# A change to a kernel

A Trainium2 kernel in raw Bass. Each change is traced through the code before it is run; then its result is given, and at the end why.

## The inputs

From the reference program:

~~~python
D_MODEL = 1024
BATCH = 1
SEQ = 512
DEPTH = 1
MEM_LEN = 256
HG_HEADS = 4
HG_KEY_DIM = 128
HG_VAL_DIM = 128
HG_KW = HG_HEADS * HG_KEY_DIM
HG_VW = HG_HEADS * HG_VAL_DIM
HG_CHUNK = 64
ATT_Q_HEADS = 8
ATT_KV_HEADS = 2
ATT_GROUP = ATT_Q_HEADS // ATT_KV_HEADS
ATT_HEAD_DIM = 64
ATT_QW = ATT_Q_HEADS * ATT_HEAD_DIM
ATT_KVW = ATT_KV_HEADS * ATT_HEAD_DIM
WINDOW = 128
ATT_BLOCK = 128
ROPE_THETA = 500000.0
ROT_DIM = ATT_HEAD_DIM // 4
MEM_HEADS = 4
MEM_HEAD_DIM = D_MODEL // MEM_HEADS
D_FF = 2816
CONV_WIDTH = 3
NORM_EPS = 1e-6
IN_SPLITS = (HG_KW, HG_KW, HG_KW, HG_VW, HG_VW, ATT_QW, ATT_KVW, ATT_KVW, D_MODEL, D_MODEL)
IN_COLS = sum(IN_SPLITS)
SPLIT_IDX = [int(c) for c in np.cumsum(IN_SPLITS)[:-1]]
DEPTH_2 = 2
N_EVEN = (DEPTH_2 + 1) // 2
N_ODD = DEPTH_2 // 2
POOL_WINDOWS = (2, 4, 8, 16)
POOL_GROUPS = len(POOL_WINDOWS)
POOL_DIM = D_MODEL // 2
POOL_GROUP_DIM = POOL_DIM // POOL_GROUPS
MLA_HEADS = 8
QK_NOPE_DIM = D_MODEL // 16
Q_BLOCK = 128
def setup_inputs(seed=0):
    out = dict(first_inputs(seed))
    for name, value in second_inputs(seed + 1).items():
        if name != "x":
            out[name + "_2"] = value
    return out
def setup_inputs(seed=0):
    import zlib
    import numpy as np
    out = dict(_drawn_inputs(seed))
    spreads = {}
    factors = {'norm_mix': 3.517,
     'hg_norm': 5.359,
     'attn_sink': 64.0,
     'norm_mem': 8.0,
     'norm_mem_kv': 8.0,
     'norm_ffn': 2.682,
     'conv_b': 7.71,
     'a_q_a_norm_2': 8.0,
     'a_kv_a_norm_2': 5.766,
     'a_q_head_norm_2': 8.0,
     'a_k_head_norm_2': 8.0,
     'ffn2_norm_2': 7.688,
     'a_pool_scale_2': 7.448}
    for name, (base, spread) in spreads.items():
        noise = np.random.default_rng([zlib.crc32(name.encode()), seed]).standard_normal(out[name].shape)
        drawn = base * np.exp(spread * noise) if base else spread * noise
        out[name] = __import__('jax').numpy.asarray(drawn.astype(out[name].dtype))
    for name, factor in factors.items():
        out[name] = (out[name] * factor).astype(out[name].dtype)
    return out
~~~

## The kernel

This version passes the check below. Parts that the changes do not touch are left out, as marked.

~~~python
from contextlib import ExitStack
import numpy as np
import concourse.bass as bass
from concourse import mybir
F32 = mybir.dt.float32
F32R = mybir.dt.float32r
U8 = mybir.dt.uint8
I32 = mybir.dt.int32
ALU = mybir.AluOpType
ACT = mybir.ActivationFunctionType
AX = mybir.AxisListType
P = 128
S = 512
D = 1024
# ... lines 15 to 17 left out
FT = FF // P
# ... lines 19 to 23 left out
MEM_HEADS, MEM_D = 4, 256
MLA_HEADS, MLA_NOPE, MLA_ROPE, MLA_V = 8, 64, 32, 64
MLA_QK = MLA_NOPE + MLA_ROPE
# ... lines 27 to 42 left out
C0, T0 = {}, {}
_c = _t = 0
for _name, _n, _m in PHASES:
    C0[_name], T0[_name] = _c, _t
# ... lines 47 to 53 left out
for _name, _n in [("norm_mix", 8), ("norm_mem", 8), ("norm_mem_kv", 8), ("norm_ffn", 8), ("final_norm", 8),
                  ("ffn1_0", 8), ("ffn1_1", 8), ("mix_0", 8), ("mix_1", 8), ("ffn2_0", 8), ("ffn2_1", 8),
                  ("hg_norm", 4), ("conv_b", 22), ("conv_w0", 22), ("conv_w1", 22), ("conv_w2", 22),
                  ("q_a_norm", 3), ("kv_a_norm", 2), ("q_head", 1), ("k_head", 1), ("k_rope", 1), ("eps_qk", 1), ("pool_scale", 4),
                  ("cc_w0", 8), ("cc_w1", 8), ("cc_w2", 8), ("sink", 8), ("lb0", 8), ("lb1", 8),
                  ("inv_freq", 1), ("rot_sign", 1), ("eps", 1), ("eps_sq", 1), ("both", 8), ("root", 8)]:
    COL[_name] = _at
    _at += _n
NPAR = _at
# ... lines 63 to 69 stand in the diff
def row(tensor, i):
    if isinstance(i, int):
        return tensor[:, i, :]
# ... lines 73 to 77 left out
def free(ap, offset, dims):
    return bass.AP(tensor=ap.tensor, offset=ap.offset + offset, ap=[ap.ap[0]] + dims)
def build(nc, stream, x_in, mem_in, pos_in, par_in, const_in, out):
    ctx = ExitStack()
    with ctx:
        TILE = 4 * S
# ... lines 84 to 88 left out
        def place(name, offset, shape, dt=F32):
            return nc.alloc_sbuf_tensor_at(name, shape, dt, offset=offset)
        H_AT, XH_AT, XL_AT = take(KT * TILE), take(KT * TILE), take(KT * TILE)
        W_AT = [take(4 * CW) for _ in range(6)]
        HID = take(2 * FT * TILE)
        TMP = take(2 * 4 * (S + 8) + 2 * TILE)
# ... lines 95 to 112 left out
        ROPE = take(2 * TILE)
# ... lines 114 to 170 left out
        pm_hi = place("pm_hi", TMP, [P, 2, S], F32R)
        pm_lo = place("pm_lo", TMP + 2 * TILE, [P, 2, S], F32R)
        mo_hi = place("mo_hi", hid(28), [P, KT, S], F32R)
        mo_lo = place("mo_lo", hid(36), [P, KT, S], F32R)
        PAD = 8
        u_p = place("u_p", hid(0), [P, 4, PAD + S])
        lat = place("lat", hid(5), [P, 6, S])
        lat_hi = place("lat_hi", hid(11), [P, 5, S], F32R)
        lat_lo = place("lat_lo", hid(16), [P, 5, S], F32R)
        lat_q2 = place("lat_q2", hid(21), [P, 5, S])
        lat_r = place("lat_r", hid(29), [P, 2, S])
# ... lines 182 to 188 stand in the diff
        causal, twice, sel = pc2[:, 0:P], pc2[:, P:2 * P], pc2[:, 2 * P:2 * P + 224]
        rope = place("rope", ROPE, [P, S])
        ident_r, causal_r = place("ident_r", ROPE + TILE, [P, P], F32R), place("causal_r", ROPE + TILE + 4 * P, [P, P], F32R)
        cat_hi = [place("cat_hi0", hid(36), [P, 4, S], F32R), place("cat_hi1", hid(20), [P, 4, S], F32R)]
        cat_lo = [place("cat_lo0", hid(40), [P, 4, S], F32R), place("cat_lo1", hid(25), [P, 4, S], F32R)]
        q_h = place("q_h", XH_AT, [P, MLA_HEADS, S])
        k_h = place("k_h", XL_AT, [P, MLA_HEADS, S])
        hd_q = [place(f"hd_q{e}", hid(tile), [P, S]) for e, tile in enumerate((34, 35, 8, 9))]
        hd_r, rq = sq, rstd[:, 0:4 * MLA_HEADS]
# ... lines 198 to 207 left out
        ps = nc.alloc_psum_tensor("ps", [P, 8, S], F32)
# ... lines 209 to 211 left out
        hi_ready, lo_ready = sem("hi_ready"), sem("lo_ready")
        chunk_done = sem("chunk_done")
        acc_evac = sem("acc_evac")
# ... lines 215 to 247 left out
        rope2_landed, lat_sq, lat_stat, lat_std, lat_recip, lat_n, lat_hi_ready, lat_ready = (
            sem("rope2_landed"), sem("lat_sq"), sem("lat_stat"), sem("lat_std"), sem("lat_recip"), sem("lat_n"), sem("lat_hi_ready"), sem("lat_ready"))
        u_pad, pool_step, pl_hi_ready, pl_ready, mla_tile, cat0_hi, cat0_ready = (
            sem("u_pad"), sem("pool_step"), sem("pl_hi_ready"), sem("pl_ready"), sem("mla_tile"), sem("cat0_hi"), sem("cat0_ready"))
        mla_const, t5_ready, kr_sum, kr_copied = sem("mla_const"), sem("t5_ready"), sem("kr_sum"), sem("kr_copied")
        hd_sq, hd_stat, hd_std, hd_rstd = sem("hd_sq"), sem("hd_stat"), sem("hd_std"), sem("hd_rstd")
# ... lines 254 to 261 left out
        def pc(name, i, n=1):
            k = COL[name] + i
            return par[:, k:k + n] if isinstance(k, int) else par[:, bass.ds(k, n)]
        def cc(name, n):
            return const_in[:, CCOL[name]:CCOL[name] + n]
        UPS = {f"up{i}": i for i in range(5)}
        FOLLOWED = {
            "mix_out": "norm_mem", "mem_o": "norm_ffn", "down0": "both", "down1": "mix_0",
            "a_out": "ffn2_0", "down2": "ffn1_1", "down3": "mix_1", "c_out": "ffn2_1", "down4": None}
        SCALE = {"mix_out": 1.0, "mem_o": 1.0, "down0": 1.0, "down1": 0.5, "a_out": 1.0, "down2": 0.5, "down3": 0.5,
# ... lines 272 to 279 left out
        def mla_done(engine, i):
            if i in MLA_LAST:
                engine.wait_ge(chunk_done, C0["mla"] + MLA_LAST.index(i) + 1)
            else:
                engine.wait_ge(mla_tile, i + 1 - sum(m < i for m in MLA_LAST))
# ... lines 285 to 290 left out
        WINDOW_BANKS = [[2, 3, 4], [0, 1, 5]]
# ... lines 292 to 315 left out
        def _(sp):
            def load(c, slot):
                src = stream[c] if isinstance(c, int) else stream[bass.ds(c, 1)].rearrange("a p n -> p (a n)")
# ... lines 319 to 337 left out
        def _(act):
            def split_hi(c):
                n, reg = c
                if isinstance(reg, int) and n + reg >= CHUNKS:
                    return
                slot = n % 2
                act.wait_ge(landed[slot], reg * 8 + 16 * (n // 2 + slot))
                if n >= 2:
                    act.wait_ge(chunk_done, reg + (n - 1))
                act.activation(w_hi[slot][:, :], stage[slot][:, :], ACT.Copy).then_inc(hi_ready, 1)
# ... lines 348 to 350 left out
            def residual(name):
                r0, t0, c0 = XR0[name], T0[name], C0[name]
                gain = FOLLOWED[name]
                per = 6 if name.startswith("down") else 2
                def step(it):
                    for pair in range(2):
                        for k in range(per // 2):
                            split_hi((c0 + 2 + pair * (per // 2) + k, it * per))
                        for e in range(2):
                            m = 2 * pair + e
                            if gain:
                                act.wait_ge(acc_evac, it * 4 + t0 + m + 1)
                                act.activation(row(x_hi, it * 4 + m), row(h, it * 4 + m), ACT.Copy,
                                               scale=pc(gain, it * 4 + m)).then_inc(x_hi_ready, 1)
                            if name == "down0":
                                act.wait_ge(both_ss, past(it * 4 + m))
                                act.activation(sq_b[:, e, :], row(h, it * 4 + m), ACT.Square,
                                               scale=pc("root", it * 4 + m)).then_inc(both_sq, 1)
# ... lines 369 to 373 left out
            def up(name):
                c0, t0, f0, conv = C0[name], T0[name], FT * UPS[name], name == "up0"
# ... lines 376 to 483 left out
            def exponentials(v):
                j, p = v // 2, v % 2
                act.wait_ge(wa_max, 2 * v + 2)
                for n in range(BLK):
                    b, c = WINDOW_AT[n]
                    w = len(WINDOW_OF[n]) * P
                    act.activation(w_s[p][:, b, c:c + w], ps[:, WINDOW_BANKS[p][b], c:c + w], ACT.Exp,
                                   bias=small[:, 4 * p + n:4 * p + n + 1], accum_out=small[:, 8 + 4 * p + n:9 + 4 * p + n])
                act.activation(small[:, 16 + 4 * p:20 + 4 * p], small[:, 4 * p:4 * p + 4], ACT.Exp,
                               bias=pc("sink", j + 4 * p)).then_inc(wa_exp, 1)
            def turned(v):
                p = v % 2
                act.wait_ge(wa_turned, v + 1)
                act.activation(w_pT[p][:, 2, :], ps[:, WINDOW_BANKS[p][2], :], ACT.Copy).then_inc(wa_pT_act, 1)
            def out_hi(j):
                act.wait_ge(wa_back, j + 1)
                act.activation(att_hi[:, j, :], ps[:, 7, :], ACT.Copy).then_inc(wa_hi, 1)
# ... lines 501 to 504 left out
            act.activation(va[:, :, :], ps[:, 7, :].rearrange("p (a n) -> p a n", a=BLK), ACT.Copy).then_inc(va_ready, 1)
# ... lines 506 to 514 left out
            def mem_rounded(a, b):
                for k in range(a, b):
                    act.wait_ge(mem_n, k + 1)
                    act.activation(mem_hi[:, k, :], mem_t[:, k % 2, :], ACT.Copy).then_inc(mem_hi_ready, 1)
            c0 = C0["merge"]
            for j in range(4):
                split_hi((c0 + 2 + j, 0))
                for e in range(2):
                    act.wait_ge(mrg_sum, 2 * j + e + 1)
                    act.activation(mrg_hi[:, 2 * j + e, :], gates(j)[1][:, e, :], ACT.Copy).then_inc(mrg_hi_ready, 1)
# ... lines 525 to 528 left out
            act.activation(mem_r, ps[:, 5, 0:MEM], ACT.Sqrt, bias=pc("eps", 0), scale=1.0 / D).then_inc(mem_std, 1)
            mem_rounded(0, KT)
            residual("mix_out")
            def mem_chunks(name, to):
                c0, t0, n0 = C0[name], T0[name], 0 if name == "mem_k" else 4
                def step(it):
                    for j in range(2):
# ... lines 536 to 538 left out
                        act.activation(to(it * 2 + j), ps[:, b:b + 2, 0:MEM], ACT.Copy).then_inc(mem_kv, 1)
# ... lines 540 to 544 left out
            def q_rounded(u):
# ... lines 546 to 548 left out
                act.activation(qm_hi[u % 2][:, :, :], qm[:, :, :], ACT.Copy).then_inc(qm_hi_ready, 1)
            def exponentials(u):
                e = u % 2
                act.wait_ge(ma_max, u * 2 + 2)
                for n in range(BLK):
                    ins = act.activation(m_p[e][:, n, :], ps[:, 4 + n // 2, (n % 2) * MEM:(n % 2 + 1) * MEM], ACT.Exp,
                                         bias=small[:, 4 * e + n:4 * e + n + 1], scale=MEM_D ** -0.5,
# ... lines 556 to 569 left out
            for u in range(MEM_HEADS):
                more = u + 1 < MEM_HEADS
                act.wait_ge(ma_turned, u + 1)
                act.activation(pm_hi[:, :, :], ps[:, 6:8, :], ACT.Copy).then_inc(pm_hi_ready, 1)
# ... lines 574 to 578 left out
                act.activation(mo_hi[:, 2 * u:2 * u + 2, :], ps[:, 6:8, :], ACT.Copy).then_inc(ma_hi, 1)
                if more:
                    divided(u + 1)
                if u + 2 < MEM_HEADS:
                    split_hi((c0 + 4 + u, 0))
# ... lines 584 to 588 left out
            act.activation(both_sum, ps[:, 5, :], ACT.Sqrt, bias=pc("eps_sq", 0), scale=1.0 / D).then_inc(std_ready, 1)
            up("up1")
            stat(NS0["renorm"])
            residual("down1")
# ... lines 593 to 599 stand in the diff
            split_hi((c0 + 3, 0))
            act.wait_ge(rope2_landed, 48)
            act.activation(ident_r[:, :], ident, ACT.Copy).then_inc(mla_const, 1)
            act.activation(causal_r[:, :], causal, ACT.Copy).then_inc(mla_const, 1)
            split_hi((c0 + 4, 0))
            def head_square(i):
                mla_done(act, 8 + i)
                act.wait_ge(hd_stat, 2 + i // 4)
                act.activation(hd_q[i % 4][:, :], ps[:, (t0 + 8 + i) % 4, :], ACT.Square).then_inc(hd_sq, 1)
# ... lines 609 to 612 left out
            act.activation(hd_q[1][:, :], lat[:, 5, :], ACT.Square).then_inc(hd_sq, 1)
            for i in (1, 0):
                act.wait_ge(lat_stat, 2 - i)
# ... lines 616 to 624 stand in the diff
                if i == 3:
                    act.wait_ge(hd_stat, 1)
# ... lines 627 to 644 stand in the diff
            act.wait_ge(hd_stat, 4)
            act.wait_ge(hd_rsplit, 1)
            act.activation(hd_r[:, :], ps[:, 5, :], ACT.Sqrt, bias=pc("eps_qk", 0)).then_inc(hd_std, 1)
            split_hi((c0 + 8, 0))
            def exponentials(v):
                e = v % 2
                act.wait_ge(la_max, 2 * v + 2)
                for n in range(BLK):
                    b, c = CAUSAL_AT[n + 1]
                    w = (n + 1) * P
                    ins = act.activation(l_p[e][:, b, c:c + w], ps[:, 3 * e + b, c:c + w], ACT.Exp, bias=small[:, 4 * e + n:4 * e + n + 1],
                                         scale=rq[:, 8 * n + v:8 * n + v + 1], accum_out=small[:, 8 + 4 * e + n:9 + 4 * e + n])
                ins.then_inc(la_exp, 1)
            def turned(v):
                e = v % 2
                act.wait_ge(la_turned, v + 1)
                act.activation(l_pT[e][:, 1, :], ps[:, 3 * e + 1, :], ACT.Copy).then_inc(la_pT_act, 1)
            def out_hi(pair):
# ... lines 663 to 668 stand in the diff
                    exponentials(v + 1)
                if v >= 3 and v % 2:
                    out_hi(v // 2 - 1)
                if 1 <= v < 5:
                    act.activation(cat_hi[0][:, v - 1, :], u_p[:, v - 1, PAD:PAD + S], ACT.Copy).then_inc(cat0_hi, 1)
                if v == 5:
                    split_hi((c0 + 9, 0))
            out_hi(3)
            residual("a_out")
            stat(NS0["a_out"])
# ... lines 679 to 685 left out
            def conv_mix(it):
                for j in range(2):
                    for k in range(3):
                        split_hi((c0 + 2 + 3 * j + k, it * 6))
                    for e in range(2):
                        act.wait_ge(cz_ready, it * 4 + 2 * j + e + 1)
                        act.activation(row(cc_hi, it * 4 + 2 * j + e), cv[:, e, :], ACT.Copy).then_inc(cc_hi_ready, 1)
# ... lines 693 to 698 left out
        def _(dve):
            for at_start in (rec_ready, mo_ready, mrg_ready, f_ready):
                dve.sem_inc(at_start, 1)
            def split_lo(c):
                n, reg = c
                if isinstance(reg, int) and n + reg >= CHUNKS:
                    return
                slot = n % 2
                dve.wait_ge(hi_ready, reg + (n + 1))
                dve.tensor_tensor(w_lo[slot][:, :], stage[slot][:, :], w_hi[slot][:, :].bitcast(F32),
                                  ALU.subtract).then_inc(lo_ready, 1)
# ... lines 710 to 713 left out
            def residual(name):
                r0, t0, c0, n0 = XR0[name], T0[name], C0[name], N0[name]
                gain, scale = FOLLOWED[name], SCALE[name]
                per = 6 if name.startswith("down") else 2
                def step(it):
                    for pair in range(2):
# ... lines 720 to 724 left out
                        for e in range(2):
# ... lines 726 to 729 left out
                            dve.scalar_tensor_tensor(hm, ps[:, (t0 + m) % 4, :], scale, hm, ALU.mult, ALU.add).then_inc(acc_evac, 1)
                        split_lo((last + 2, it * per))
                        for e in range(2):
                            m = 2 * pair + e
                            if gain:
                                dve.wait_ge(x_hi_ready, it * 4 + (r0 + m + 1))
                                dve.scalar_tensor_tensor(row(x_lo, it * 4 + m), row(h, it * 4 + m), pc(gain, it * 4 + m),
                                                         row(x_hi, it * 4 + m).bitcast(F32), ALU.mult, ALU.subtract).then_inc(x_ready, 1)
# ... lines 738 to 742 left out
            def up(name):
                c0, t0, f0, conv = C0[name], T0[name], FT * UPS[name], name == "up0"
                def step(it):
                    dve.wait_ge(chunk_done, it * 2 + (c0 + 1))
                    for e in range(2):
                        dve.tensor_tensor(gate_b[:, e, 1:1 + S], ps[:, (t0 + e) % 4, :], rstd[:, :], ALU.mult).then_inc(acc_evac, 1)
                    split_lo((c0 + 2, it * 2))
                    dve.wait_ge(f_ready, past(it * 2 + f0))
                    if conv:
                        for e in range(2):
                            f = it * 2 + e
                            g = gate_b[:, e, :]
                            dve.wait_ge(acc_evac, it * 4 + (t0 + e + 1))
                            dve.tensor_scalar(up_b[:, e, :], g[:, 1:1 + S], pc("conv_w1", f), pc("conv_b", f), ALU.mult, ALU.add).then_inc(conv_step, 1)
                            dve.wait_ge(conv_step, it * 6 + 3 * e + 1)
                            dve.scalar_tensor_tensor(up_b[:, e, :], g[:, 0:S], pc("conv_w0", f), up_b[:, e, :], ALU.mult, ALU.add).then_inc(conv_step, 1)
                            dve.wait_ge(conv_step, it * 6 + 3 * e + 2)
                            dve.scalar_tensor_tensor(up_b[:, e, :], g[:, 2:2 + S], pc("conv_w2", f), up_b[:, e, :], ALU.mult, ALU.add).then_inc(conv_step, 1)
                    dve.wait_ge(chunk_done, it * 2 + (c0 + 2))
                    for e in range(2):
                        if conv:
                            dve.wait_ge(silu_ready, it * 2 + (f0 + e + 1))
                        dve.tensor_tensor(up_b[:, e, :], ps[:, (t0 + 2 + e) % 4, :], rstd[:, :], ALU.mult).then_inc(acc_evac, 1)
# ... lines 766 to 802 left out
            c0, t0 = C0["qf"], T0["qf"]
# ... lines 804 to 869 left out
            def ls_heads(it):
# ... lines 871 to 904 left out
                for level in range(9):
                    for e in range(2):
                        a_diag = free(A[e][:, :, :], 0, [[S + P, BLK], [1, P]])
                        bank = 4 + 2 * e + level % 2
# ... lines 909 to 991 left out
            t0 = T0["kv_a"]
# ... lines 993 to 1026 left out
            c0, t0 = C0["merge"], T0["merge"]
# ... lines 1028 to 1054 left out
            def mem_chunks(name, to, hi):
                c0, t0, n0 = C0[name], T0[name], 0 if name == "mem_k" else 4
# ... lines 1057 to 1069 left out
            def q_normed(u):
# ... lines 1071 to 1074 left out
                dve.tensor_tensor(qm[:, :, :], ps[:, b:b + 2, :], free(rstd[:, :], 0, [[0, 2], [1, S]]), ALU.mult).then_inc(acc_evac, 2)
            def q_rest(u):
                dve.wait_ge(acc_evac, t2 + 2 * u + 2)
                dve.wait_ge(qm_hi_ready, u + 1)
                dve.tensor_tensor(qm_lo[u % 2][:, :, :], qm[:, :, :], qm_hi[u % 2][:, :, :].bitcast(F32), ALU.subtract).then_inc(qm_ready, 1)
# ... lines 1080 to 1096 left out
            for u in range(MEM_HEADS):
# ... lines 1098 to 1101 left out
                dve.tensor_tensor(pm_lo[:, :, :], ps[:, 6:8, :], pm_hi[:, :, :].bitcast(F32), ALU.subtract).then_inc(ma_pT, 1)
# ... lines 1103 to 1107 left out
                for d in range(2):
                    dve.tensor_tensor(mo_lo[:, 2 * u + d, :], ps[:, 6 + d, :], mo_hi[:, 2 * u + d, :].bitcast(F32),
                                      ALU.subtract).then_inc(mo_ready, 1)
# ... lines 1111 to 1128 left out
            c0, t0 = C0["a_in"], T0["a_in"]
            def a_in(j, split=True):
                dve.wait_ge(chunk_done, c0 + j + 1)
                for e in range(2):
                    i = 2 * j + e
                    target = lat[:, i, :] if i < 6 else u_p[:, i - 6, PAD:PAD + S]
                    dve.tensor_tensor(target, ps[:, (t0 + i) % 4, :], rstd[:, :], ALU.mult).then_inc(acc_evac, 1)
# ... lines 1136 to 1139 left out
            dve.wait_ge(rope2_landed, 48)
            dve.wait_ge(acc_evac, t0 + 6)
            dve.scalar_tensor_tensor(t5[:, :], lat[:, 5, :], pc("k_rope", 0), rope[:, :], ALU.mult, ALU.mult).then_inc(t5_ready, 1)
# ... lines 1143 to 1146 left out
            def lat_rest(n, i):
                dve.wait_ge(lat_hi_ready, n + 1)
                dve.tensor_tensor(lat_lo[:, i, :], lat[:, i, :], lat_hi[:, i, :].bitcast(F32), ALU.subtract).then_inc(lat_ready, 1)
# ... lines 1150 to 1156 left out
            lat_rest(0, 3)
            lat_rest(1, 4)
            dve.wait_ge(lat_recip, 2)
# ... lines 1160 to 1167 stand in the diff
                    dve.wait_ge(hd_sq, 2 + i)
                elif 8 <= i < 16:
# ... lines 1170 to 1176 stand in the diff
                    ins = dve.tensor_copy(v_mla[:, i - 4, :], src)
                elif i < 16:
                    ins = dve.scalar_tensor_tensor(q_h[:, i - 8, :], src, pc("q_head", 0), rope[:, :], ALU.mult, ALU.mult)
                else:
                    ins = dve.tensor_scalar(u_p[:, i - 16, PAD:PAD + S], src, pc("pool_scale", i - 16), None, ALU.mult)
                ins.then_inc(acc_evac, 1)
# ... lines 1183 to 1213 stand in the diff
                return (small[:, 56 + 4 * e:60 + 4 * e], small[:, 4 * e:4 * e + 4], small[:, 8 + 4 * e:12 + 4 * e],
                        small[:, 24 + 4 * e:28 + 4 * e])
            def maxima(v):
                e = v % 2
                mx, nm, _, _ = cols(e)
                for bank, blocks in enumerate(SCORE_BANKS):
                    dve.wait_ge(la_scores, 3 * v + bank + 1)
# ... lines 1221 to 1224 left out
                if v == 0:
                    dve.wait_ge(hd_rstd, 2)
                dve.wait_ge(la_max, 2 * v + 1)
                dve.scalar_tensor_tensor(nm, mx, -1.0, free(rq, v, [[MLA_HEADS, BLK]]), ALU.mult, ALU.mult).then_inc(la_max, 1)
# ... lines 1229 to 1239 left out
            def out_divided(v):
# ... lines 1241 to 1244 left out
                dve.tensor_tensor(o_t[v // 2 % 2][:, :, half:half + MLA_V], ps[:, 6, :].rearrange("p (a n) -> p a n", a=BLK)[:, :, half:half + MLA_V],
                                  free(rd, 0, [[1, BLK], [0, MLA_V]]), ALU.mult).then_inc(la_ot, 1)
            def out_lo(pair):
                dve.wait_ge(la_hi, pair + 1)
                dve.tensor_tensor(cat_lo[1][:, pair, :], ps[:, 7, :], cat_hi[1][:, pair, :].bitcast(F32), ALU.subtract).then_inc(cat1_ready, 1)
            maxima(0)
            maxima(1)
# ... lines 1252 to 1257 stand in the diff
                if v:
                    out_divided(v - 1)
                if v == 3:
                    split_lo((C0["mla"] + 3, 0))
                if v + 2 < MLA_HEADS:
# ... lines 1263 to 1265 left out
                if v == 6:
                    split_lo((C0["mla"] + 4, 0))
            out_divided(MLA_HEADS - 1)
# ... lines 1269 to 1279 left out
            def conv_taps(it, j):
                for e in range(2):
# ... lines 1282 to 1284 left out
                    dve.tensor_scalar(y, u[:, 2:2 + S], pc("cc_w2", f), None, ALU.mult).then_inc(cv_step, 1)
                    dve.wait_ge(cv_step, it * 12 + (6 * j + 3 * e + 1))
                    dve.scalar_tensor_tensor(y, u[:, 1:1 + S], pc("cc_w1", f), y, ALU.mult, ALU.add).then_inc(cv_step, 1)
                    dve.wait_ge(cv_step, it * 12 + (6 * j + 3 * e + 2))
                    dve.scalar_tensor_tensor(y, u[:, 0:S], pc("cc_w0", f), y, ALU.mult, ALU.add).then_inc(cv_step, 1)
            def conv_mix(it):
                for j in range(2):
# ... lines 1292 to 1299 left out
                    for e in range(2):
                        f = it * 4 + 2 * j + e
                        dve.wait_ge(cc_hi_ready, it * 4 + 2 * j + e + 1)
                        dve.tensor_tensor(row(cc_lo, f), cv[:, e, :], row(cc_hi, f).bitcast(F32), ALU.subtract).then_inc(cc_ready, 1)
# ... lines 1304 to 1309 left out
        def _(pool):
# ... lines 1311 to 1336 left out
            def up(name):
                t0, f0 = T0[name], FT * UPS[name]
                def step(it):
                    for e in range(2):
                        pool.wait_ge(silu_ready, it * 2 + (f0 + e + 1))
                        pool.wait_ge(acc_evac, it * 4 + (t0 + 2 + e + 1))
# ... lines 1343 to 1383 left out
            for m in range(KT):
                pool.tensor_scalar(h[:, m, :], h[:, m, :], pc("final_norm", m), None, ALU.mult).then_inc(renormed, 1)
# ... lines 1386 to 1391 left out
            pool.wait_ge(chunk_done, C0["a_in"])
            pool.memset(u_p[:, :, 0:PAD], 0.0)
# ... lines 1394 to 1399 stand in the diff
                    return u_p[:, g, cut]
                n = slice(g.start, g.stop) if i % 2 else slice(g.start + 3, g.stop + 3)
                return win[:, n, cut]
            for i in range(4):
                if i:
                    pool.wait_ge(pool_step, i)
                g = slice(i, 4)
                pool.tensor_tensor(window(i + 1, g), window(i, g), window(i, g, 1 << i), ALU.add).then_inc(pool_step, 1)
# ... lines 1408 to 1420 stand in the diff
            up("up3")
            sums("down3")
# ... lines 1423 to 1437 left out
        def _(pe):
# ... lines 1439 to 1447 left out
            def begin(c, t, n, reg_c=0, reg_t=0):
                pe.wait_ge(lo_ready, reg_c + (c + 1))
# ... lines 1450 to 1475 left out
            def linear(name, x, ready=None, n=None, before=None, width=S):
                c0, t0 = C0[name], T0[name]
# ... lines 1478 to 1489 left out
            def down(name):
                c0, t0, f0 = C0[name], T0[name], FT * UPS["up" + name[4:]]
                def pair(j, it):
                    t = t0 + 2 * j
                    for i in range(3):
                        c = c0 + 3 * j + i
                        pe.wait_ge(lo_ready, it * 6 + (c + 1))
# ... lines 1497 to 1510 left out
            def first(c):
                for k in range(KT):
                    if c == 0:
                        pe.wait_ge(x_ready, k + 1)
                    if k % 2 == 0:
                        pe.wait_ge(lo_ready if k == 6 else first_lo, c + 1 if k == 6 else 3 * c + k // 2 + 1)
# ... lines 1517 to 1539 left out
            def ls_heads(it):
# ... lines 1541 to 1544 left out
                for level in range(LEVELS):
                    w = 1 << (level - 1) if level else 0
                    for e in range(2):
                        bank = 4 + 2 * e + level % 2
# ... lines 1549 to 1619 left out
            def scores(v):
# ... lines 1621 to 1631 left out
                for b, blocks in enumerate(WINDOW_ORDER):
                    bank = WINDOW_BANKS[p][b]
# ... lines 1634 to 1807 left out
            pe.wait_ge(rope2_landed, 48)
# ... lines 1809 to 1812 left out
            pe.matmul(ps[:, 4, :], sel[:, 0:P], hd_q[1][:, :], start=True, stop=False).then_inc(hd_stat, 1)
            def key_sums():
                pe.wait_ge(hd_sq, 5)
                for g in range(4):
                    mm = pe.matmul(ps[32 * g:32 * g + 32, 4, :], sel[:, P:P + 32], hd_q[KEY_SQUARE[g]][:, :], start=False, stop=True)
                mm.then_inc(hd_stat, 1)
# ... lines 1819 to 1825 stand in the diff
            x_tiles(4, 4, KT)
            c, t = C0["mla"], T0["mla"]
# ... lines 1828 to 1834 stand in the diff
                    for k in range(2):
                        mm = products(ps[:, bank, :], w_at(chunk, k * S + i * P, P), (lat_hi[:, 3 + k, :], lat_lo[:, 3 + k, :]),
                                      k == 0, k == 1)
                elif i < 8:
                    b = i - 4
                    for k in range(2):
                        mm = products(ps[:, bank, :], (lat_hi[:, 3 + k, b * P:(b + 1) * P], lat_lo[:, 3 + k, b * P:(b + 1) * P]),
                                      w_at(chunk, 2 * S + k * S, S), k == 0, k == 1)
                elif i < 16:
                    if i == 8:
                        pe.wait_ge(lat_ready, 5)
                    for k in range(3):
                        mm = products(ps[:, bank, :], w_at(chunk, ((i - 8) % 5) * 3 * P + k * P, P), (lat_hi[:, k, :], lat_lo[:, k, :]),
                                      k == 0, k == 2)
                else:
                    pe.wait_ge(pl_ready, 4)
                    mm = products(ps[:, bank, :], w_at(chunk, 9 * P + (i - 16) * P, P), (pl_hi[:, i - 16, :], pl_lo[:, i - 16, :]), True, True)
                mm.then_inc(chunk_done if i in MLA_LAST else mla_tile, 1)
            def spread(v):
# ... lines 1854 to 1858 left out
                own = free(ident_r[:, :], 32 * (v // 2) + v % 2, [[0, P]])
                out_ap = ps[:, 6 + v % 2, :]
                pe.matmul(out_ap, own, hd_rhi[:, :], start=True, stop=False)
# ... lines 1862 to 1871 stand in the diff
                if i == 5:
# ... lines 1873 to 1882 stand in the diff
                mm = pe.transpose(ps[:, 6, n * P:(n + 1) * P], hd_r[:, n * P:(n + 1) * P], ident)
            mm.then_inc(rq_turned, 1)
            def scores(v):
                e = v % 2
                if v >= 2:
# ... lines 1888 to 1894 stand in the diff
                        w = (n + 1) * P
                        pe.matmul(ps[:, 3 * e + b, at_col:at_col + w], q_h[:, v, n * P:(n + 1) * P], k_h[:, v, 0:w], start=True, stop=False)
                        mm = pe.matmul(ps[:, 3 * e + b, at_col + n * P:at_col + w], ident_r[:, :], causal_r[:, :], start=False, stop=True)
# ... lines 1898 to 1908 left out
            def values(v):
                e = v % 2
                pe.wait_ge(la_pT, v + 1)
# ... lines 1912 to 1917 stand in the diff
                        at = at_col + (n - kb) * P
                        mm = pe.matmul(ps[:, 6, n * P + MLA_V * e:n * P + MLA_V * (e + 1)], l_pT[e][:, b, at:at + P],
# ... lines 1920 to 1928 left out
            def cat(k):
                return cat_hi[k // 4][:, k % 4, :], cat_lo[k // 4][:, k % 4, :]
# ... lines 1931 to 1938 stand in the diff
                    values(v - 1)
                if v == 6:
# ... lines 1941 to 1944 left out
                if v + 2 < MLA_HEADS:
# ... lines 1946 to 1948 left out
            values(MLA_HEADS - 1)
# ... lines 1950 to 1994 left out
def _stream(a):
# ... lines 1996 to 2010 left out
    for layer in range(2):
        out += _up(a["ffn1_w_gate_2"][layer], a["ffn1_w_up_2"][layer]) + _down(a["ffn1_w_down_2"][layer])
        if layer == 0:
            wi = a["a_w_in_2"][0]
            cut = POOL + Q_LORA + KV_LORA
            rope = np.zeros((D, P), np.float32)
# ... lines 2017 to 2033 left out
def _params(a):
    par = np.zeros((P, NPAR), np.float32)
    def put(name, cols):
        par[:cols.shape[0], COL[name]:COL[name] + cols.shape[1]] = cols
# ... lines 2038 to 2066 left out
def _constants():
    c = np.zeros((P, NCONST), np.float32)
    i, j = np.arange(P)[:, None], np.arange(P)[None, :]
    def put(name, a):
        c[:a.shape[0], CCOL[name]:CCOL[name] + a.shape[1]] = a
# ... lines 2072 to 2083 left out
    put("causal", np.where(j <= i, 0.0, NEG))
    put("twice", ((i >= MLA_NOPE) & (j >= MLA_NOPE) & (i % MLA_ROPE == j % MLA_ROPE)).astype(np.float32))
    sel = np.zeros((P, 224))
    for g in range(4):
        sel[MLA_NOPE:MLA_QK, 32 * g:32 * g + 2] = 1.0
    sel[:MLA_NOPE, P] = 1.0
    sel[MLA_NOPE:, P + 1] = 1.0
    sel[:MLA_QK, P + 32] = 1.0
    sel[:MLA_QK, P + 65] = 1.0
    put("sel", sel)
    freq = np.float32(10000.0) ** (-np.arange(0, MLA_ROPE, 2, dtype=np.float32) / np.float32(MLA_ROPE))
# ... lines 2095 to 2103 stand in the diff
    lv = np.arange(7)[None, :, None]
    return (((s >> lv) != (t >> lv)) & ((s >> (lv + 1)) == (t >> (lv + 1)))).astype(np.float32)
def kernel(**inputs):
# ... lines 2107 to 2109 left out
    arrays = {
        "stream": _stream(a),
        "x": np.ascontiguousarray(a["x"][0].T.reshape(KT, P, S).transpose(1, 0, 2)),
        "mem": np.ascontiguousarray(a["mem"][0].T.reshape(KT, P, MEM).transpose(1, 0, 2)),
# ... lines 2114 to 2124 left out
~~~

## The check

Each version is built for the chip and then run in the instruction-level simulator with its race detector on. The run must end, and the outputs must be finite and agree with the reference within bounds. A version can fail by a data race, a semaphore race, a deadlock, NaN or inf, wrong values, a read of memory that it has not written, or a refusal by the build. The simulator fills memory that was never written with NaN and refuses most reads of bytes that still belong to an earlier tile. The race detector takes semaphore waits and drains, with what follows from them, as order. Queue order serves between TensorE's matmuls and transposes, except in the row-tile case below; on another engine it does not order a compute instruction's write after an earlier compute instruction's read, whatever the distance. It also counts as data races, when nothing orders them, two engines on one PSUM bank and 32-partition quadrant, reads included; two matmuls from different row tiles of one tiling mode into one bank and quadrant; and two Pool instructions in which different Q7 cores both read or both write the same 16 partitions, the cores being counted from each operand's start partition. A wait on an engine's compute instruction covers its earlier compute instructions. Most reads of SBUF or PSUM bytes last written under another tensor's name are refused, padding included.

## Change 1, to the kernel above

~~~diff
--- before.py
+++ after.py
@@ -63,7 +63,7 @@
 CCOL = {}
 _at = 0
 for _name, _n in [("ident", P), ("ones", P), ("band", 384), ("perm1", P), ("causal", P), ("twice", P), ("sel", 224),
-                  ("rope", S), ("count", 4 * S), ("levels", 7 * P)]:
+                  ("rope", S), ("count", 4 * 16), ("levels", 7 * P)]:
     CCOL[_name] = _at
     _at += _n
 NCONST = _at
@@ -182,7 +182,7 @@
         pl_hi = place("pl_hi", hid(21), [P, 4, S], F32R)
         pl_lo = place("pl_lo", hid(25), [P, 4, S], F32R)
         win = place("win", hid(36), [P, 7, PAD + S])
-        cnt = place("cnt", TMP, [P, 4, S])
+        cnt = place("cnt", TMP, [P, 4, 16])
         v_mla = place("v_mla", hid(29), [P, BLK, MLA_HEADS * MLA_V])
         t5 = place("t5", hid(31), [P, S])
         pc2 = place("pc2", hid(33), [P, 2 * P + 224])
@@ -593,7 +593,7 @@
             act.wait_ge(chunk_done, C0["a_in"])
             act.dma_start(rope[:, :], cc("rope", S)).then_inc(rope2_landed, 16)
             act.dma_start(pc2[:, :], const_in[:, CCOL["causal"]:CCOL["causal"] + 2 * P + 224]).then_inc(rope2_landed, 16)
-            act.dma_start(cnt[:, :, :], cc("count", 4 * S).rearrange("p (a n) -> p a n", a=4)).then_inc(rope2_landed, 16)
+            act.dma_start(cnt[:, :, :], cc("count", 4 * 16).rearrange("p (a n) -> p a n", a=4)).then_inc(rope2_landed, 16)
             stat(NS0["down1"])
             c0, t0 = C0["a_in"], T0["mla"]
             split_hi((c0 + 2, 0))
@@ -616,9 +616,12 @@
                 act.activation(lat_r[:, i, :], ps[:, 5 + i, :], ACT.Sqrt, bias=pc("eps", 0),
                                scale=1.0 / (Q_LORA if i == 0 else KV_LORA)).then_inc(lat_std, 1)
             split_hi((c0 + 5, 0))
-            for n, i in enumerate((3, 4, 0, 1, 2)):
+            def lat_rounded(n, i):
                 act.wait_ge(lat_n, n + 1)
                 act.activation(lat_hi[:, i, :], lat[:, i, :], ACT.Copy).then_inc(lat_hi_ready, 1)
+            lat_rounded(0, 3)
+            lat_rounded(1, 4)
+            split_hi((c0 + 6, 0))
             for i in range(4):
                 mla_done(act, i)
                 src = ps[:, (t0 + i) % 4, :]
@@ -627,18 +630,21 @@
                 act.activation(hd_q[KEY_SQUARE[i]][:, :], src, ACT.Square)
                 act.activation(k_h[0:MLA_NOPE, 2 * i + 1, :], src[MLA_NOPE:2 * MLA_NOPE], ACT.Copy).then_inc(hd_sq, 1)
                 if i == 1:
-                    split_hi((c0 + 6, 0))
+                    for n in range(3):
+                        lat_rounded(2 + n, n)
             act.wait_ge(kr_sum, 1)
-            act.activation(k_h[MLA_NOPE:P, :, :], free(ps[MLA_NOPE:P, 5, :], 0, [[0, MLA_HEADS], [1, S]]), ACT.Copy).then_inc(kr_copied, 1)
-            act.wait_ge(hd_stat, 2)
-            act.activation(hd_r[:, :], ps[:, 4, :], ACT.Sqrt, bias=pc("eps", 0), scale=1.0 / MLA_QK).then_inc(hd_std, 1)
+            for e in range(2):
+                if e:
+                    act.wait_ge(hd_stat, 2)
+                    act.activation(hd_r[:, :], ps[:, 4, :], ACT.Sqrt, bias=pc("eps", 0), scale=1.0 / MLA_QK).then_inc(hd_std, 1)
+                act.activation(k_h[MLA_NOPE:P, 4 * e:4 * e + 4, :], free(ps[MLA_NOPE:P, 5, :], 0, [[0, 4], [1, S]]), ACT.Copy).then_inc(kr_copied, 1)
             split_hi((c0 + 7, 0))
             head_square(0)
             act.wait_ge(hd_rstd, 1)
             act.activation(hd_rhi[:, :], hd_r[:, :], ACT.Copy).then_inc(hd_rhi_ready, 1)
             for i in range(1, 8):
                 head_square(i)
-                if i == 6:
+                if i == 3:
                     for g in range(4):
                         act.wait_ge(pool_step, 8 + g + 1)
                         act.activation(pl_hi[:, g, :], u_p[:, g, PAD:PAD + S], ACT.Copy).then_inc(pl_hi_ready, 1)
@@ -663,6 +669,8 @@
                 act.wait_ge(la_back, pair + 1)
                 act.activation(cat_hi[1][:, pair, :], ps[:, 7, :], ACT.Copy).then_inc(la_hi, 1)
             exponentials(0)
+            mla_done(act, 18)
+            act.activation(u_p[:, 2, PAD:PAD + S], ps[:, 7, :], ACT.Copy, scale=pc("pool_scale", 2)).then_inc(acc_evac, 1)
             for v in range(MLA_HEADS):
                 turned(v)
                 if v + 1 < MLA_HEADS:
@@ -1160,8 +1168,7 @@
             for i in range(3):
                 lat_normed(2 + i, i)
             a_in(4, False)
-            for i in range(3):
-                lat_rest(2 + i, i)
+            split_lo((c0 + 6, 0))
             t0 = T0["mla"]
             def mla_evac(i):
                 if i < 4:
@@ -1170,7 +1177,7 @@
                     dve.wait_ge(hd_sq, i - 2)
                 else:
                     mla_done(dve, i)
-                src = ps[:, (t0 + i) % 4, :]
+                src = ps[:, (t0 + i) % 4 if i < 19 else 6, :]
                 if i < 4:
                     ins = dve.tensor_copy(k_h[0:MLA_NOPE, 2 * i, :], src[0:MLA_NOPE])
                 elif i < 8:
@@ -1183,31 +1190,37 @@
             def key_normed(v):
                 dve.wait_ge(la_spread, v + 1)
                 if v == 0:
-                    dve.wait_ge(kr_copied, 1)
+                    dve.wait_ge(kr_copied, 2)
                 dve.scalar_tensor_tensor(k_h[:, v, :], k_h[:, v, :], pc("k_head", 0), ps[:, 6 + v % 2, :], ALU.mult, ALU.mult).then_inc(la_norm, 1)
             for i in range(7):
                 mla_evac(i)
-                if i == 1:
-                    split_lo((c0 + 6, 0))
+                if i in (1, 2):
+                    for n in range(2 * i - 2, min(2 * i, 3)):
+                        lat_rest(2 + n, n)
             dve.wait_ge(hd_std, 1)
             dve.reciprocal(hd_r[:, :], hd_r[:, :]).then_inc(hd_rstd, 1)
             mla_evac(7)
-            split_lo((C0["mla"] + 2, 0))
-            mla_evac(8)
             dve.wait_ge(hd_rstd, 1)
             dve.wait_ge(hd_rhi_ready, 1)
             dve.tensor_tensor(hd_rlo[:, :], hd_r[:, :], hd_rhi[:, :].bitcast(F32), ALU.subtract).then_inc(hd_rsplit, 1)
+            mla_evac(8)
             mla_evac(9)
+            split_lo((C0["mla"] + 2, 0))
             for i in range(2, 8):
                 mla_evac(8 + i)
                 for v in SPREAD_AT[i]:
                     key_normed(v)
-                if i == 6:
+                if i == 2:
+                    dve.wait_ge(pool_step, 8)
+                    for g in range(4):
+                        u = u_p[:, g, PAD:PAD + S]
+                        dve.scalar_tensor_tensor(u, win[:, g if g % 2 == 0 else g + 3, PAD:PAD + S], 0.5 ** (g + 1), u, ALU.mult, ALU.subtract).then_inc(pool_step, 1)
+                if i == 4:
                     for g in range(4):
                         dve.wait_ge(pl_hi_ready, g + 1)
                         dve.tensor_tensor(pl_lo[:, g, :], u_p[:, g, PAD:PAD + S], pl_hi[:, g, :].bitcast(F32), ALU.subtract).then_inc(pl_ready, 1)
-            for i in range(16, 20):
-                mla_evac(i)
+            mla_evac(16)
+            mla_evac(17)
             dve.wait_ge(rq_turned, 1)
             dve.reciprocal(rq.rearrange("p (n m g) -> p n m g", n=BLK, m=2), free(ps[:, 6, :], 0, [[P, BLK], [1, 2], [32, 4]])).then_inc(hd_rstd, 1)
             def cols(e):
@@ -1252,6 +1265,8 @@
             for v in range(MLA_HEADS):
                 denominators(v)
                 turned(v)
+                if v == 0:
+                    mla_evac(19)
                 if 2 <= v < 6:
                     dve.wait_ge(cat0_hi, v - 1)
                     dve.tensor_tensor(cat_lo[0][:, v - 2, :], u_p[:, v - 2, PAD:PAD + S], cat_hi[0][:, v - 2, :].bitcast(F32), ALU.subtract).then_inc(cat0_ready, 1)
@@ -1394,6 +1409,7 @@
             pool.memset(win[:, :, 0:PAD], 0.0).then_inc(u_pad, 1)
             pool.wait_ge(u_pad, 1)
             pool.wait_ge(acc_evac, T0["a_in"] + 10)
+            pool.wait_ge(lo_ready, C0["mla"] + 2)
             def window(i, g, shift=0):
                 cut = slice(PAD - shift, PAD + S - shift)
                 if i == 0:
@@ -1408,13 +1424,8 @@
             pool.wait_ge(rope2_landed, 48)
             pool.wait_ge(pool_step, 4)
             for g in range(4):
-                b = window(g + 1, slice(g, g + 1))
+                b = window(g + 1, slice(g, g + 1))[:, :, 0:16]
                 pool.tensor_tensor(b, b, cnt[:, g:g + 1, :], ALU.mult).then_inc(pool_step, 1)
-            for g in range(4):
-                b = window(g + 1, slice(g, g + 1))
-                pool.wait_ge(pool_step, 4 + g + 1)
-                u = u_p[:, g:g + 1, PAD:PAD + S]
-                pool.tensor_tensor(u, b, u, ALU.subtract).then_inc(pool_step, 1)
             sums("a_out")
             up("up2")
             sums("down2")
@@ -1819,7 +1830,7 @@
             def query_sums(m):
                 pe.wait_ge(hd_sq, 9 + 4 * m)
                 if m == 0:
-                    pe.wait_ge(kr_copied, 1)
+                    pe.wait_ge(kr_copied, 2)
                 for g in range(4):
                     mm = pe.matmul(ps[32 * g:32 * g + 32, 5, :], sel[:, P + 32 + 32 * m:P + 64 + 32 * m], hd_q[g][:, :], start=(m == 0), stop=(m == 1))
                 mm.then_inc(hd_stat, 1)
@@ -1828,7 +1839,7 @@
             def mla_out(i):
                 chunk = c + sum(i > m for m in MLA_LAST)
                 begin(chunk, t + i, 1)
-                bank = (t + i) % 4
+                bank = (t + i) % 4 if i < 18 else 25 - i
                 if i < 4:
                     if i == 0:
                         pe.wait_ge(lat_ready, 2)
@@ -1862,10 +1873,10 @@
                 pe.matmul(out_ap, own, hd_rlo[:, :], start=False, stop=True).then_inc(la_spread, 1)
             for i in range(2):
                 mla_out(i)
-            for i in range(2, 6):
+            for i in range(2, 7):
                 mla_out(i)
             key_sums()
-            for i in range(6, 9):
+            for i in range(7, 9):
                 mla_out(i)
             for i in range(1, 8):
                 mla_out(8 + i)
@@ -1873,10 +1884,9 @@
                     query_sums(0)
                 for v in SPREAD_AT.get(i, []):
                     spread(v)
-            for i in range(16, 20):
-                mla_out(i)
-                if i == 17:
-                    query_sums(1)
+            mla_out(16)
+            query_sums(1)
+            mla_out(17)
             pe.wait_ge(la_norm, MLA_HEADS)
             pe.wait_ge(hd_std, 2)
             for n in range(BLK):
@@ -1888,7 +1898,7 @@
                     pe.wait_ge(la_pT, v - 1)
                     pe.wait_ge(la_pT_act, v - 1)
                 else:
-                    pe.wait_ge(acc_evac, T0["a_out"] - 1 + e)
+                    pe.wait_ge(acc_evac, T0["a_out"] - 2)
                 for blocks in SCORE_BANKS:
                     for n in blocks:
                         b, at_col = CAUSAL_AT[n + 1]
@@ -1912,6 +1922,8 @@
                 pe.wait_ge(la_pT_act, v + 1)
                 if v:
                     pe.wait_ge(la_ot, v)
+                else:
+                    pe.wait_ge(acc_evac, T0["a_out"])
                 for n in range(BLK):
                     for kb in range(n + 1):
                         b, at_col = CAUSAL_AT[BLK - kb]
@@ -1931,8 +1943,12 @@
             c, t = C0["a_out"], T0["a_out"]
             scores(0)
             scores(1)
+            mla_out(18)
             for v in range(MLA_HEADS):
                 turn(v)
+                if v == 0:
+                    pe.wait_ge(hd_rstd, 2)
+                    mla_out(19)
                 if v >= 3 and v % 2:
                     back(v // 2 - 1)
                 if v:
@@ -2095,9 +2111,9 @@
     ang = np.arange(S, dtype=np.float32)[:, None] * freq[None, :]
     cos, sin = np.cos(ang).T, np.sin(ang).T
     put("rope", np.concatenate([np.ones((MLA_NOPE, S)), cos, cos, -sin, sin]))
-    count = np.stack([1.0 / np.minimum(np.arange(1, S + 1), 2 << g) for g in range(4)])
+    count = np.stack([(2 << g) / np.minimum(np.arange(1, 17), 2 << g) for g in range(4)])
     put("levels", _level_masks().reshape(P, -1))
-    put("count", np.broadcast_to(count.reshape(1, -1), (P, 4 * S)))
+    put("count", np.broadcast_to(count.reshape(1, -1), (P, 4 * 16)))
     return c
 def _level_masks():
     s, t = np.arange(P)[:, None, None], np.arange(P)[None, None, :]
~~~

### Trace

1. The hunks in order.
   - `count` constants shrink to 4*16, and `cnt` (at TMP) and its DMA shrink with them.
   - ACT: `lat_rounded` is split around `split_hi((c0 + 6, 0))`. The `k_h` rotary copy becomes two halves, so `kr_copied` reaches 2. The `pl_hi` rounding moves to i == 3.
   - ACT evacuates tile 18 from bank 7 into `u_p[:, 2]` and increments `acc_evac`.
   - DVE: `split_lo(c0+6)` comes earlier and `lat_rest` later. Tile 19 is read from bank 6. `hd_rsplit` and `split_lo(mla+2)` move. The pooled difference moves here from Pool. Tile 18 leaves this engine and tile 19 moves to v == 0.
   - Pool: a new wait on `lo_ready`, count products over 16 columns, and no subtraction.
   - PE: `kr_copied` 2, banks 7 and 6 for tiles 18 and 19, `key_sums` after tile 6, `query_sums(1)` after tile 16, new waits in `scores` and `values`, and tiles 18 and 19 issued inside attention.
   - Host: `count` values.

2. Count arithmetic. The table holds `(2 << g) / min(k, 2 << g)` for k = 1..16, and DVE scales by `0.5 ** (g + 1)`. For g = 0, k = 1 the product is 2·0.5 = 1. For g = 3, k = 5 it is 16/5/16 = 1/5, and at k = 16 and beyond it is 1/16. These are the old reciprocals. `levels` follows through `CCOL`. The slice `[:, :, 0:16]` starts at PAD, so it is positions 0..15 against `cnt[:, g:g+1, :]`, both [P,1,16].

3. Does DVE read the right window? `window(g+1, ...)` uses win[g] for odd g+1 and win[g+3] for even g+1. DVE uses `g if g % 2 == 0 else g + 3`: 0, 4, 2, 6. They match, and `win*c - u` keeps the sign.

4. `pool_step`. Window additions give 1..4 and count products 5..8, all on Pool. DVE waits for 8 and then adds 9..12. ACT's waits 9..12 are met by DVE only, after 8. The RAW on `win` and the WAR against Pool's `u_p` reads are covered by that wait.

5. Can Pool's new wait hang? `lo_ready >= C0["mla"] + 2` is met by `split_lo(c0+6)`, with n + 1 = c0 + 7. That needs `split_hi(c0+6)`, which needs `chunk_done` c0 + 5 and `lat_n` 2. In the printed part none of these needs the pooling. DVE first waits for `pool_step` after `mla_evac(10)`, much later.

6. Latent rounding. ACT gives `lat_hi_ready` 3..5 after the key tile i = 1. DVE at i = 1 runs n = 0, 1 and at i = 2 runs n = 2, because `min(4, 3)` is 3. So `lat_ready` reaches 5 for PE's tile 8. `mla_evac(1)` needs `hd_sq` 3, which ACT increments before those roundings. `split_lo(c0+6)` rewrites its slot after `a_in(4)` waited for `chunk_done` c0 + 5.

7. Key statistics. PE issues tiles 0..6, then `key_sums` with `hd_sq` 5. Tile 6 needs early evacuations only, and DVE makes evacuations 0..6 before waiting for `hd_std`. ACT copies heads 0..3, waits for `hd_stat` 2, takes the root of bank 4, then copies heads 4..7. `query_sums(0)` and `key_normed(0)` both wait for `kr_copied` 2, so bank 5 is not overwritten, nor `k_h` used, before both halves finish.

8. DVE waits for `hd_rhi_ready` before `mla_evac(8)`. ACT needs chunk mla done (tile 7) and tile 8 first. PE's tile 8 needs `lat_ready` 5 and `lo_ready` mla+2, both given. The left-out wait in `begin` would ask for evacuations of the tiles that held the bank, 0..4, which are done. `split_lo(mla+2)` after evacuation 9 is before tile 13, its first user. No cycle appears.

9. Middle of the query tiles. `mla_evac(10)` needs `head_square(2)`. ACT then does `head_square(3)` and waits for the differences, which DVE issues at i = 2. `mla_evac(12)` needs `head_square(4)`, hence `query_sums(0)` after PE's tile 13. Tile 13's bank was freed by evacuation 9, already done. `pl_lo` at i = 4 then finds `pl_hi_ready`. `query_sums(1)` waits for `hd_sq` 13, given by `head_square(7)` (6 + 7), and its later position leaves `hd_stat` 4 intact.

10. `acc_evac` with two incrementers. Let T = T0["a_out"] = T0["mla"] + 20. DVE makes the first 18. `scores(0)` and `scores(1)` wait for T − 2, and tile 18 is issued after them, so ACT cannot have supplied part of that count. ACT's and DVE's last two are unordered with each other. A wait at T − 1 would be ambiguous, but `values(0)` waits for T, which needs both. Later counts follow it on PE. Tile 18's completion is `mla_tile` 17: seven from 0..6, four from 8..11, six from 13..18. Tile 19 gives `chunk_done`.

11. Banks. PE waited for `la_norm` 8 before the transposes, so bank 7 is free for tile 18, and 25 − 18 = 7 agrees with ACT. Tile 19 takes 25 − 19 = 6; `hd_rstd` 2 orders it after DVE's read of the transposes. `values(0)` reuses bank 6 after T. `back(0)` at v = 3 uses bank 7 after the same wait. `scores(1)` takes banks 3..5; T − 2 covers bank 3, `hd_std` 2 covers bank 5.

12. Hang check in attention. `exponentials(0)` needs `maxima(0)`, after DVE's evacuation 17. PE then issues tile 18 and `turn(0)`. DVE finishes `turned(0)` and waits for tile 19, which PE issues after `turn(0)`. `scores(2)` needs both `turned(0)` parts, and ACT reaches its part after evacuating tile 18. `values(0)` comes at v = 1. All advance.

13. `u_p[:, 2]` is written and read by ACT, and the Trainium skill's VectorE page warns that a same-engine RAW can be stale, also for ScalarE. ACT reads it at v = 3, after `la_turned` 4. PE's `turn(3)` follows `values(0)`, which waited for T, so the write is complete. `u_p[:, 3]` at v = 4 is covered alike. The WAR against `pl_hi` and `pl_lo` reads runs through `pl_ready` 4, PE and `mla_tile`. For evacuations 16 and 17 the same chain ends in DVE's `mla_done`.

14. Do weights and `pl_hi`/`pl_lo` survive to tiles 18 and 19? `split_hi(c0+9)`, the next user of their slot, waits for `chunk_done` c0 + 8, tile 19's count. `cat_hi[1]` and `cat_lo[1]` overlay `pl_hi` and `pl_lo`, but are first written after `back(0)`, later on PE than tile 19. `cat_hi[0]` over `win` is written at v ≥ 1, after DVE's products. The placements of `l_p`, `l_pT` and `o_t` are left out. An overlay on hid(21..28) would matter, but no printed line shows one.

15. Nothing traced fails. The riskiest new access is the late pair of tiles through banks 7 and 6 with `acc_evac` shared by ACT and DVE, closed by `pe.wait_ge(acc_evac, T0["a_out"])` in `values(0)`. The remaining doubt is the unseen placement of the attention buffers. The forecast is a pass.

Verdict before the run: it passes the check (chance of passing: 82 in 100).

### Result

The version deadlocked.

~~~text
DeadlockException: Deadlock detected!
simulate(): machine quiescent with 28 timeline(s) still parked — deadlock:
  core 0 I-10723: parked on SemWait { wait: SyncWait { sync_type: semaphore, id: 103, ant_name: Some("lo_ready"), wait_mode: sem_ge_imm, wait_value: Some(124), wait_reg: None }, receive_overhead_ns: 12 }
  core 0 I-13731: parked on SemWait { wait: SyncWait { sync_type: semaphore, id: 103, ant_name: Some("lo_ready"), wait_mode: sem_ge_reg, wait_value: None, wait_reg: Some("SP_tmp_190") }, receive_overhead_ns: 0 }
  core 0 I-1536: parked on SemWait { wait: SyncWait { sync_type: semaphore, id: 218, ant_name: Some("mla_tile"), wait_mode: sem_ge_imm, wait_value: Some(17), wait_reg: None }, receive_overhead_ns: 8 }
  core 0 I-4176: parked on SemWait { wait: SyncWait { sync_type: semaphore, id: 238, ant_name: Some("la_turned"), wait_mode: sem_ge_imm, wait_value: Some(1), wait_reg: None }, receive_overhead_ns: 7 }
[cut]
~~~

## Trying a fix

The message shows `mla_tile` 17 unmet, which is `mla_done(act, 18)`: 18 + 1 less two lower entries of `MLA_LAST`. `la_turned` 1 is also unmet, so `turn(0)` has not finished. PE is thus likely the engine parked on `lo_ready` 124, inside `mla_out(18)`. That function reads `c` and `t` from its enclosing scope when called, and change 1 calls it after `c, t = C0["a_out"], T0["a_out"]`. So `chunk` becomes `C0["a_out"] + 2`, and `begin` waits for `C0["a_out"] + 3` instead of `C0["mla"] + 3`. DVE reaches later splits only after `turn(0)`, which follows tile 18 on PE: a cycle. Tile 19 has the same slip. The function needs its own mla bases; binding them inside it leaves the later users of `c, t` alone. DVE's tile 19 takes bank 6 without `t0`.

~~~diff
--- before.py
+++ after.py
@@ -1838,4 +1838,5 @@
             c, t = C0["mla"], T0["mla"]
             def mla_out(i):
+                c, t = C0["mla"], T0["mla"]
                 chunk = c + sum(i > m for m in MLA_LAST)
                 begin(chunk, t + i, 1)
~~~

With local bases, tiles 18 and 19 ask for `lo_ready` at `C0["mla"] + 3`, given by `split_lo(C0["mla"] + 2)`, and take their weights from that chunk. Tile 18 then releases ACT, and `turn(0)` releases DVE. Tiles before 18 see the same values as before. What the hang hid is the late pair itself: a buffer of attention overlaying `pl_hi` or `pl_lo`, or a race on banks 6 and 7. Of overlays, the printed lines show only that of `cat_hi[1]` and `cat_lo[1]`, which are first written after `back(0)`, and they show no such race, so a pass is likely. Chance of passing: 84 in 100.

The patched version passed the check.

The run confirms that binding the mla bases inside `mla_out` cures the deadlock. It shows no race on banks 6 and 7 and no refused overlay of `pl_hi` or `pl_lo`; the patched version was not run on a chip. The message names no engine for its waits on `lo_ready` 124, `mla_tile` 17 and `la_turned` 1. That PE held the parked `lo_ready` wait is read from the code and borne out by the patch, which alters nothing but `mla_out`. The value of `C0["a_out"]` and the body of DVE's `turned` are left out, so neither the number 124 nor DVE's wait for `turn(0)` can be recounted from the printed lines. The patch adds no wait and gives up no part of the change, whose other hunks were not tested one by one.

## Why change 1 failed

A nested Python function looks up its free variables when it is called, so its waits follow the values that the enclosing scope holds at the time of the call. The rule comes from Python scoping in the code. The kernel before the change issued all twenty tiles before rebinding `c, t`. The Trainium skill's page on debugging hangs lists an unsatisfiable set of semaphore waits as a cause of hangs, so a chip would hang too (not run).

The trace in hindsight. Step 12 went wrong. It said "PE then issues tile 18 and `turn(0)`" and "All advance", but it never evaluated the wait inside `begin` for the moved call. Steps 10 and 11 hold in what they say of the completion count and of `25 - i`, which depend on neither `c` nor `t`, but they did not look at the variables beside them. Step 9 has a slip that played no part in the hang: `query_sums(1)` moved from after tile 17 to after tile 16, so its new position is earlier, not later.

The deciding lines are printed. `mla_out` has no local `c` or `t`. The change's last PE hunk shows `c, t = C0["a_out"], T0["a_out"]` as context, three lines above the added `mla_out(18)`. `begin` shows `pe.wait_ge(lo_ready, reg_c + (c + 1))`.

Step 14 took the mla chunk for both late tiles, although `w_at(chunk, ...)` would have received `C0["a_out"] + 2`. Its argument about the weights applies to the patched version, where `chunk` is the mla one again. Step 15 inherits the error in "Nothing traced fails" and in leaving only the placement of the attention buffers in doubt.

To carry over. When a change moves a call of a nested Python helper to a later place, list the helper's free variables, find any rebinding between the old and new call sites, and recompute its semaphore waits and the chunks, banks or addresses it picks with the values that hold at the new call.
